# A change to a kernel

A Trainium2 kernel in Tile. Each change is traced through the code before it is run; then its result is given, and at the end why.

## The inputs

From the reference program:

~~~python
D_MODEL = 1024
BATCH = 1
SEQ = 512
DEPTH = 1
GRID_W = 64
CTX_LEN = 256
D_CONV = 1024
CONV_WIDTH = 31
N_HEADS = 8
QK_NOPE = 128
QK_ROPE = 64
V_DIM = 128
Q_LORA = 384
KV_LORA = 256
ROPE_THETA = 10000.0
Q_BLOCK = 128
ATTN_SCALE = (QK_NOPE + QK_ROPE) ** -0.5
D_FF = ((8 * D_MODEL // 3 + 255) // 256) * 256
EPS = 1e-6
_OFF_Q = 2 * D_CONV
_OFF_KV = _OFF_Q + Q_LORA
_OFF_KR = _OFF_KV + KV_LORA
_OFF_GATE = _OFF_KR + QK_ROPE
D_IN = _OFF_GATE + 2 * D_MODEL
kernel_name = "hybrid_conformer_mla_dit_block"
_first_inputs = setup_inputs
_narrow_inputs = setup_inputs
~~~

The reference program's inputs, by name, type and shape:

~~~text
x: float32 [1, 512, 1024]
c: float32 [1, 1024]
ctx: float32 [1, 256, 1024]
c_ctx: float32 [1024]
w_mod: float32 [1, 1024, 6144]
b_mod: float32 [1, 6144]
g_mix: float32 [1, 1024]
g_ffn: float32 [1, 1024]
w_in: float32 [1, 1024, 4800]
g_q: float32 [1, 384]
g_kv: float32 [1, 256]
w_uq: float32 [1, 384, 1536]
w_ukv: float32 [1, 256, 2048]
w_o_mla: float32 [1, 1024, 1024]
w_dw: float32 [1, 31, 1024]
b_dw: float32 [1, 1024]
ln_g: float32 [1, 1024]
ln_b: float32 [1, 1024]
w_pw: float32 [1, 1024, 1024]
w_out: float32 [1, 1024, 1024]
w_13: float32 [1, 1024, 5632]
w_2: float32 [1, 2816, 1024]
g_final: float32 [1024]
~~~

## The kernel

This version passes the check below.

~~~python
import itertools
from contextlib import ExitStack, contextmanager
import numpy as np
import concourse.bass as bass
import concourse.tile as tile
from concourse import mybir
from concourse._compat import with_exitstack
F32 = mybir.dt.float32
F32R = mybir.dt.float32r
AF = mybir.ActivationFunctionType
ALU = mybir.AluOpType
AX = mybir.AxisListType
ET = mybir.EngineType
PSUM = bass.MemoryType.PSUM
P = 128
D = 1024
KD = D // P
S = 512
C = 256
H = 8
TAPS = 31
PAD = TAPS // 2
FF = 2816
KF = FF // P
EPS = 1e-6
TAPS_LATER = 3000
WB = 512
W_BUFS = 6
CONV1 = 18
WK_AT = (0, 4)
MODS = (3, 3, 3)
MCOLS = (2, 4, 7)
POOL_TILES = (0, 2, 4)
CTX_LATER = 150
PE_KC = (2, 2, 2, 2, 2, 2, 2, 2)
WARM = (34, 9, 3)
SCALE = (128 + 64) ** -0.5
VEC = {}
_off = 0
for _n, _w in (("c", 8), ("cc", 8), ("b_mod", 48), ("g_mix", 8), ("g_ffn", 8), ("g_q", 3), ("g_kv", 2),
               ("b_dw", 8), ("ln_g", 8), ("ln_b", 8), ("g_final", 8), ("w_dw", 8 * TAPS)):
    VEC[_n] = (_off, _off + _w)
    _off += _w
NVEC = _off
@with_exitstack
def block_kernel(ctx: ExitStack, tc: tile.TileContext, I, out):
    nc = tc.nc
    pe, act, dve, pool, sp = nc.tensor, nc.scalar, nc.vector, nc.gpsimd, nc.sync
    cp = ctx.enter_context(tc.tile_pool(name="cp", bufs=1))
    wp = ctx.enter_context(tc.tile_pool(name="wp", bufs=3))
    ap = ctx.enter_context(tc.tile_pool(name="ap", bufs=61))
    tp = ctx.enter_context(tc.tile_pool(name="tp", bufs=3))
    sm = ctx.enter_context(tc.tile_pool(name="sm", bufs=4))
    bp = ctx.enter_context(tc.tile_pool(name="bp", bufs=4))
    pp = ctx.enter_context(tc.tile_pool(name="pp", bufs=1, space=PSUM))
    count = [0]
    def nm(s):
        count[0] += 1
        return f"{s}{count[0]}"
    @contextmanager
    def later(offset):
        tc.cur_priority += offset
        yield
        tc.cur_priority -= offset
    def slot(dt=F32, n=512):
        return ap.tile([P, n], dt, tag="act", name=nm("a"))
    def temp(n=512, dt=F32):
        return tp.tile([P, n], dt, tag="tmp", name=nm("t"))
    def small(n, tag="sm"):
        return sm.tile([P, n], F32, tag=f"{tag}{n}", name=nm("s"))
    def pair():
        return (bp.tile([P, 512], F32R, tag="ph", name=nm("ph"), bufs=3),
                bp.tile([P, 512], F32R, tag="pl", name=nm("pl"), bufs=3))
    def split_scaled(src, hi, lo):
        act.activation(hi, src, AF.Copy, scale=SCALE)
        dve.scalar_tensor_tensor(out=lo, in0=src, scalar=SCALE, in1=hi.bitcast(F32), op0=ALU.mult, op1=ALU.subtract)
    def split(src, hi, lo):
        act.copy(hi, src)
        dve.tensor_tensor(out=lo, in0=src, in1=hi.bitcast(F32), op=ALU.subtract)
    def load_w(src, n=1024):
        raw = wp.tile([P, n], F32, tag="wr", name=nm("wr"))
        sp.dma_start(out=raw, in_=src)
        return raw
    def w_slots(n):
        return tuple([wp.tile([P, WB], F32R, tag=t, name=nm(t), bufs=W_BUFS)[:, 0:min(WB, n - a)] for a in range(0, n, WB)]
                     for t in ("wh", "wl"))
    def wc(tiles, o, n=P):
        return tiles[o // WB][:, o % WB:o % WB + n]
    def w_hi(w, raw):
        for i, h in enumerate(w[0]):
            act.copy(h, raw[:, i * WB:i * WB + h.shape[-1]])
    def w_lo(w, raw):
        for i, (h, l) in enumerate(zip(*w)):
            dve.tensor_tensor(out=l, in0=raw[:, i * WB:i * WB + h.shape[-1]], in1=h.bitcast(F32), op=ALU.subtract)
    def split_w(raw, n=1024):
        w = w_slots(n)
        w_hi(w, raw)
        w_lo(w, raw)
        return w
    def wtile(src, n=1024):
        return split_w(load_w(src, n), n)
    def mm3(ps, wh, wl, ah, al, first, last):
        pe.matmul(ps, lhsT=wh, rhs=ah, start=first, stop=False)
        pe.matmul(ps, lhsT=wh, rhs=al, start=False, stop=False)
        pe.matmul(ps, lhsT=wl, rhs=ah, start=False, stop=last)
    def gemm(ps, w, acts, sl=slice(None)):
        wh, wl = w
        n = len(acts)
        for k, (ah, al) in enumerate(acts):
            mm3(ps, wc(wh, k * P), wc(wl, k * P), ah[:, sl], al[:, sl], k == 0, k == n - 1)
    vec = cp.tile([P, NVEC], F32, name="vec")
    sp.dma_start(out=vec, in_=I["vec"])
    cst = cp.tile([P, 768], F32, name="cst")
    rope_t, ident, stackm = cst[:, 0:512], cst[:, 512:640], cst[:, 640:768]
    def v(name, i=None, n=1):
        a, b = VEC[name]
        return vec[:, a:b] if i is None else vec[:, a + i:a + i + n]
    ones = cp.tile([P, P], F32, name="ones")
    dve.memset(ones, 1.0)
    mhalf = cp.tile([P, 4], F32, name="mhalf")
    dve.memset(mhalf, -0.5)
    mean_m = cp.tile([P, P], F32, name="mean_m")
    dve.memset(mean_m, 1.0 / D)
    sc = cp.tile([P, 16], F32, name="sc")
    act.activation(sc, vec[:, 0:16], AF.Silu)
    bm1 = cp.tile([P, 16], F32, name="bm1")
    dve.tensor_scalar(out=bm1[:, 0:8], in0=v("b_mod", 8, 8), scalar1=1.0, scalar2=None, op0=ALU.add)
    dve.tensor_scalar(out=bm1[:, 8:16], in0=v("b_mod", 32, 8), scalar1=1.0, scalar2=None, op0=ALU.add)
    wdw = cp.tile([P, KD * TAPS], F32, name="wdw")
    dve.tensor_scalar(out=wdw, in0=v("w_dw"), scalar1=0.5, scalar2=None, op0=ALU.mult)
    modc = cp.tile([P, 32], F32, name="modc")
    def rstd_cols(ps, n, nb):
        var = small(nb, "var")
        dve.tensor_scalar(out=var, in0=ps, scalar1=1.0 / n, scalar2=EPS, op0=ALU.mult, op1=ALU.add)
        r = small(nb, "rst")
        pool.tensor_tensor(out=r, in0=var, in1=mhalf[:, 0:nb], op=ALU.pow)
        return r
    def spread(r, nb, psp):
        dg = temp(nb * P)
        dve.tensor_tensor(
            out=dg.rearrange("p (b j) -> p b j", b=nb),
            in0=ident.unsqueeze(1).to_broadcast([P, nb, P]),
            in1=r.unsqueeze(2).to_broadcast([P, nb, P]), op=ALU.mult)
        bc = psp(nb * P)
        pe.matmul(bc, lhsT=ones, rhs=dg, start=True, stop=True)
        return bc
    def colsum(ps, sq, nb, first, last):
        for b in range(nb):
            pe.matmul(ps[:, b:b + 1], lhsT=sq[:, b * P:(b + 1) * P], rhs=ones[:, 0:1],
                      start=first and b == 0, stop=last and b == nb - 1)
    def ps_x(n=512):
        return pp.tile([P, 512], F32, tag="x", name=nm("px"), bufs=4)[:, 0:n]
    def ps_s():
        return pp.tile([P, 1024], F32, tag="s", name=nm("ps"), bufs=2)
    hx = [(slot(F32R), slot(F32R)) for _ in range(KD)]
    def wide():
        return bp.tile([P, 768], F32, tag="p", name=nm("p"))
    def mod_steps(c, after, acc):
        acc += [slot(), slot()]
        for kc in range(8):
            for e in range(2):
                md = wide()[:, 0:512]
                dve.tensor_copy(out=md[:, 0:1], in_=after[:, 0:1])
                sp.dma_start(out=md, in_=I["w_mod25"][c, kc, :, e * 512:e * 512 + 512])
                if kc:
                    dve.scalar_tensor_tensor(out=acc[e], in0=md, scalar=sc[:, kc:kc + 1], in1=acc[e], op0=ALU.mult, op1=ALU.add)
                else:
                    dve.tensor_scalar(out=acc[e], in0=md, scalar1=sc[:, kc:kc + 1], scalar2=None, op0=ALU.mult)
                yield
    def mod_chunk(c, after):
        acc = []
        pump(mod_steps(c, after, acc), 99)
        return acc
    def mod_cols(c, acc):
        ps = ps_x(8)
        for i in range(8):
            pe.matmul(ps[:, i:i + 1], lhsT=acc[i // 4][:, (i % 4) * P:(i % 4 + 1) * P], rhs=ones[:, 0:1], start=True, stop=True)
        col = modc[:, c * 8:c * 8 + 8]
        dve.tensor_tensor(out=col, in0=ps, in1=bm1[:, 8:16] if c == 2 else v("b_mod", 16 + c * 8, 8), op=ALU.add)
        if c == 0:
            dve.tensor_scalar(out=col, in0=col, scalar1=0.5, scalar2=None, op0=ALU.mult)
        elif c == 2:
            dve.tensor_tensor(out=col, in0=col, in1=v("g_ffn", 0, 8), op=ALU.mult)
    xs, mods, wq, hcs, mcs = [], [], [], [], []
    def load_mod(k):
        t = [slot() for _ in range(4)]
        for j in range(4):
            sp.dma_start(out=t[j], in_=I["w_mod01"][k, :, 2 * j:2 * j + 2, :])
        mods.append(t)
        t = wide()
        sp.dma_start(out=t, in_=I["w_q"][k])
        wq.append(t)
    ab = (ps_s(), ps_s())
    accx = [ab[j // 2][:, (j % 2) * 512:(j % 2) * 512 + 512] for j in range(4)] + [ps_x(), ps_x()]
    tiny = ps_x
    def token_rstd(srcs, n):
        nb = n // P
        ssq = slot(n=n)
        for k in range(KD):
            sq = ssq if k == 0 else temp(n)
            act.activation(sq, srcs[k], AF.Square)
            if k:
                dve.tensor_tensor(out=ssq, in0=ssq, in1=sq, op=ALU.add)
        st = tiny(nb)
        colsum(st, ssq, nb, True, True)
        bc = spread(rstd_cols(st, D, nb), nb, tiny)
        r = slot(n=n)
        act.copy(r, bc)
        return r
    def modulated(src, bc, ss, hi, lo, n):
        t = temp(n)
        dve.scalar_tensor_tensor(out=t, in0=src, scalar=ss[:, 1:2], in1=bc, op0=ALU.mult, op1=ALU.mult)
        act.activation(hi, t, AF.Identity, bias=ss[:, 0:1])
        dve.scalar_tensor_tensor(out=lo, in0=t, scalar=ss[:, 0:1], in1=hi.bitcast(F32), op0=ALU.add, op1=ALU.subtract)
    def slab(k, kc):
        return mods[k][kc // 2][:, (kc % 2) * 256:(kc % 2) * 256 + 256]
    gm, sss = [], {}
    def gemv(k, a, b):
        if a == 0:
            gm.append(bp.tile([P, 512], F32, tag="ph", name=nm("gm"), bufs=3)[:, 0:256] if PE_KC[k] < 8 else None)
        for kc in range(a, min(b, 8 - PE_KC[k])):
            if kc == 0:
                dve.tensor_scalar(out=gm[k], in0=slab(k, kc), scalar1=sc[:, kc:kc + 1], scalar2=None, op0=ALU.mult)
            else:
                dve.scalar_tensor_tensor(out=gm[k], in0=slab(k, kc), scalar=sc[:, kc:kc + 1],
                                         in1=gm[k], op0=ALU.mult, op1=ALU.add)
    def mod_sum(k, m=None, n=0):
        ps = tiny(2)
        for j in range(2):
            ops = [(slab(k, kc), sc[:, kc:kc + 1]) for kc in range(8 - n, 8)]
            if m is not None:
                ops.append((m, ones[:, 0:1]))
            for i, (l, r) in enumerate(ops):
                pe.matmul(ps[:, j:j + 1], lhsT=l[:, j * P:(j + 1) * P], rhs=r, start=i == 0, stop=i == len(ops) - 1)
        return ps
    def warm(n):
        ps = tiny(P)
        for _ in range(n):
            pe.matmul(ps, lhsT=ones, rhs=ones, start=True, stop=True)
    def shift_scale(k, ps):
        ss = small(2, "ss")
        dve.tensor_scalar(out=ss[:, 0:1], in0=ps[:, 0:1], scalar1=v("b_mod", k), scalar2=None, op0=ALU.add)
        dve.tensor_scalar(out=ss[:, 1:2], in0=ps[:, 1:2], scalar1=bm1[:, k:k + 1], scalar2=v("g_mix", k),
                          op0=ALU.add, op1=ALU.mult)
        return ss
    def ctx_scale(k, a, b):
        for kc in range(a, b):
            act.activation(slab(k, kc), slab(k, kc), AF.Copy, scale=sc[:, 8 + kc:9 + kc])
    def ctx_sum(k):
        md = mods[k]
        for i, j in ((0, 1), (2, 3), (0, 2)):
            pool.tensor_tensor(out=md[i], in0=md[i], in1=md[j], op=ALU.add)
        if k % 2 == 0:
            mcs.append(slot())
        pool.tensor_tensor(out=mcs[-1][:, k % 2 * 256:k % 2 * 256 + 256], in0=md[0][:, 0:256], in1=md[0][:, 256:512], op=ALU.add)
    kva, qa, kvac, cw = [], [], [], []
    conv, o_t = [None] * KD, [None] * H
    def mm_steps(ps, w, acts):
        wh, wl = w
        n = len(acts)
        for k, (ah, al) in enumerate(acts):
            a_, b_ = wc(wh, k * P), wc(wl, k * P)
            for i, (l, r) in enumerate(((a_, ah), (a_, al), (b_, ah))):
                pe.matmul(ps, lhsT=l, rhs=r, start=k == 0 and i == 0, stop=k == n - 1 and i == 2)
                yield
    def conv_steps(i, wg=None, wa=None):
        u = bp.tile([P, S + 2 * PAD], F32, tag="u", name=nm("u"), bufs=4)
        yield u
        ps = ps_x()
        yield from mm_steps(ps, wg or wtile(I["w_in"][3 + KD + i]), hx)
        sg = temp()
        act.activation(sg, ps, AF.Tanh, scale=0.5)
        ps = ps_x()
        yield from mm_steps(ps, wa or wtile(I["w_in"][3 + i]), hx)
        pool.memset(u[:, 0:PAD], 0.0)
        pool.memset(u[:, PAD + S:], 0.0)
        dve.scalar_tensor_tensor(out=u[:, PAD:PAD + S], in0=sg, scalar=1.0, in1=ps, op0=ALU.add, op1=ALU.mult)
    def pump(it, n):
        for _ in range(n):
            if next(it, it) is it:
                break
    def conv_gemm(i):
        it = conv_steps(i)
        u = next(it)
        pump(it, 99)
        return u
    def conv_taps(i, u):
        a = slot()
        conv[i] = a
        for j in range(TAPS):
            wcol = wdw[:, i * TAPS + j:i * TAPS + j + 1]
            if j == 0:
                (pool if i in POOL_TILES else dve).tensor_scalar(
                    out=a, in0=u[:, 0:S], scalar1=wcol, scalar2=v("b_dw", i), op0=ALU.mult, op1=ALU.add)
            elif i in POOL_TILES:
                t = bp.tile([P, S], F32, tag="tap", name=nm("tap"), bufs=1)
                pool.tensor_tensor(out=t, in0=u[:, j:j + S], in1=wcol.to_broadcast([P, S]), op=ALU.mult)
                pool.tensor_tensor(out=a, in0=a, in1=t, op=ALU.add)
            else:
                dve.scalar_tensor_tensor(out=a, in0=u[:, j:j + S], scalar=wcol, in1=a, op0=ALU.mult, op1=ALU.add)
    def evac(ps, n=512):
        h, l = slot(F32R), slot(F32R)
        split(ps, h, l)
        return h, l
    vt = {}
    def prep_v(wh, wl, g):
        tiles = []
        for j in range(3):
            ps = ps_x()
            for b in range(2):
                tb = 2 * j + b
                for k in range(2):
                    ah, al = kva[k] if tb < 4 else kvac[k]
                    o = (tb if tb < 4 else tb - 4) * P
                    dst = ps[:, b * 256:(b + 1) * 256]
                    rh, rl = wc(wh, k * 256, 256), wc(wl, k * 256, 256)
                    pe.matmul(dst, lhsT=ah[:, o:o + P], rhs=rh, start=k == 0, stop=False)
                    pe.matmul(dst, lhsT=ah[:, o:o + P], rhs=rl, start=False, stop=False)
                    pe.matmul(dst, lhsT=al[:, o:o + P], rhs=rh, start=False, stop=k == 1)
            tiles.append(evac(ps))
        vt[g] = tiles
    kt = {}
    def prep_kx(wh, wl):
        ps = ps_x()
        for k in range(2):
            o = 768 + k * P
            mm3(ps, wc(wh, o), wc(wl, o), kva[k][0], kva[k][1], k == 0, k == 1)
        return evac(ps)
    def prep_kc(wh, wl, h, kx):
        ps = ps_x(C)
        for k in range(2):
            o = 768 + k * P
            mm3(ps, wc(wh, o), wc(wl, o), kvac[k][0], kvac[k][1], k == 0, k == 1)
        kc = slot(F32R)
        split(ps, kc[:, 0:C], kc[:, C:2 * C])
        kt[h] = (kx, (kc[:, 0:C], kc[:, C:2 * C]))
    qt = {}
    def prep_q(wh, wl, h):
        ps = ps_x()
        for k in range(3):
            o = k * 256 + P
            mm3(ps, wc(wh, o), wc(wl, o), qa[k][0], qa[k][1], k == 0, k == 2)
        t = temp()
        dve.tensor_tensor(out=t, in0=ps, in1=rope_t, op=ALU.mult)
        ps = ps_x()
        for k in range(3):
            o = k * 256
            mm3(ps, wc(wh, o), wc(wl, o), qa[k][0], qa[k][1], k == 0, k == 2)
        qn = slot(F32R), slot(F32R)
        split_scaled(ps, *qn)
        ps = ps_x()
        pe.matmul(ps, lhsT=stackm, rhs=t, start=True, stop=True)
        qs = slot(F32R)
        act.activation(qs, ps, AF.Copy, scale=SCALE)
        dve.scalar_tensor_tensor(out=qs[64:128, :], in0=ps[64:128, :], scalar=SCALE, in1=qs[64:128, :].bitcast(F32),
                                 op0=ALU.mult, op1=ALU.subtract)
        qt[h] = (qn, qs)
    def prep(h):
        w = wtile(I["w_uq"][h])
        prep_q(*w, h)
        prep_kc(*w, h, prep_kx(*w))
        if h % 2 == 0:
            prep_v(*wtile(I["w_uv"][h // 2], 512), h // 2)
    def scores(h, qb):
        (qh, ql), qs = qt[h]
        (kxh, kxl), (kch, kcl) = kt[h]
        s = ps_s()
        q0 = qb * P
        for i, (l, rx_, rc_) in enumerate((
                (qh, kxh, kch), (qh, kxl, kcl), (ql, kxh, kch),
                (qs, krh, krc[:, 0:C]), (qs, krl, krc[:, C:2 * C]))):
            pe.matmul(s[:, 0:512], lhsT=l[:, q0:q0 + P], rhs=rx_, start=i == 0, stop=i == 4)
            pe.matmul(s[:, 512:768], lhsT=l[:, q0:q0 + P], rhs=rc_, start=i == 0, stop=i == 4)
        nmx = small(1, "nmx")
        dve.reduce_max(nmx, s[:, 0:768], axis=AX.X, negate=True)
        p = wide()
        den = small(1, "den")
        act.activation(p, s[:, 0:768], AF.Exp, bias=nmx, accum_out=den)
        r = small(1, "r")
        dve.reciprocal(r, den)
        act.activation(p, p, AF.Copy, scale=r)
        return p
    def attend(h, ps_):
        g, e = h // 2, h % 2
        po = ps_x()
        for kb in range(6):
            pt = ps_x()
            for qb in range(4):
                pe.transpose(pt[:, qb * P:(qb + 1) * P], ps_[qb][:, kb * P:(kb + 1) * P], ident)
            ph, pl = pair()
            split(pt, ph, pl)
            vh, vl = vt[g][kb // 2]
            o = (kb % 2) * 256 + e * P
            mm3(po, vh[:, o:o + P], vl[:, o:o + P], ph, pl, kb == 0, kb == 5)
        a = slot()
        act.copy(a, po)
        o_t[h] = a
    def conv_tile(i):
        u = conv_gemm(i)
        with later(TAPS_LATER):
            conv_taps(i, u)
    def gate_w(i, after=None):
        raw = wp.tile([P, D], F32, tag="wr", name=nm("wr"))
        if after is not None:
            act.copy(raw[:, 0:1], after[:, 0:1])
        sp.dma_start(out=raw, in_=I["w_in"][i])
        return split_w(raw)
    def gate(i, after=None, w=None):
        w = w or gate_w(i, after)
        ps = ps_x()
        gemm(ps, w, hx)
        t = slot()
        act.activation(t, ps, AF.Tanh, scale=0.5)
        return t
    sg_mla = [None] * KD
    def gate_mla(i, after=None, w=None):
        sg_mla[i] = gate(19 + KD + i, after, w)
    with tc.manual_schedule(engines={ET.PE, ET.DVE, ET.Activation, ET.Pool, ET.SP}):
        for k in range(KD):
            t = slot()
            sp.dma_start(out=t, in_=I["xT"][:, k, :])
            xs.append(t)
        load_mod(0)
        sp.dma_start(out=cst, in_=I["cst"])
        load_mod(1)
        load_mod(2)
        load_mod(3)
        ssq = slot()
        for k in range(KD):
            sq = ssq if k == 0 else temp()
            act.activation(sq, xs[k], AF.Square)
            if k:
                dve.tensor_tensor(out=ssq, in0=ssq, in1=sq, op=ALU.add)
        warm(WARM[0])
        st = tiny(4)
        colsum(st, ssq, 4, True, True)
        warm(WARM[1])
        w = w_slots(768)
        w_hi(w, wq[0])
        gemv(0, 0, 2)
        r = rstd_cols(st, D, 4)
        gemv(0, 2, 5)
        bc = spread(r, 4, tiny)
        gemv(0, 5, 8)
        rx = slot()
        act.copy(rx, bc)
        ps = mod_sum(0, gm[0], PE_KC[0])
        warm(WARM[2])
        w_lo(w, wq[0])
        for k in range(KD):
            nxt = k + 1 < KD
            if k + 4 < KD:
                load_mod(k + 4)
            if k == 1:
                cs = [slot() for _ in range(4)]
                for j in range(4):
                    sp.dma_start(out=cs[j], in_=I["ctxT"][:, j, :])
                ctxs = [cs[i // 2][:, (i % 2) * C:(i % 2) * C + C] for i in range(KD)]
            if k == 4:
                load_c = [load_w(I["w_in"][3 + o]) for o in (KD, 0, KD + 1, 1)]
            ctx_scale(k, 0, 3)
            if nxt:
                gemv(k + 1, 0, 3)
                w2 = w_slots(768)
                w_hi(w2, wq[k + 1])
            ss = shift_scale(k, ps)
            hh, hl = hx[k]
            t = temp()
            dve.scalar_tensor_tensor(out=t, in0=xs[k], scalar=ss[:, 1:2], in1=rx, op0=ALU.mult, op1=ALU.mult)
            act.activation(hh, t, AF.Identity, bias=ss[:, 0:1])
            if nxt:
                gemv(k + 1, 3, 5)
            dve.scalar_tensor_tensor(out=hl, in0=t, scalar=ss[:, 0:1], in1=hh.bitcast(F32), op0=ALU.add, op1=ALU.subtract)
            if nxt:
                gemv(k + 1, 5, 8)
                w_lo(w2, wq[k + 1])
            if k >= KD - 2:
                cw.append(split_w(load_c[k - KD + 2]))
            ctx_scale(k, 3, 8)
            ctx_sum(k)
            for j in range(6):
                pe.matmul(accx[j], lhsT=wc(w[0], j * P), rhs=hh, start=k == 0, stop=False)
            if nxt:
                ps = mod_sum(k + 1, gm[k + 1], PE_KC[k + 1])
            for j in range(6):
                pe.matmul(accx[j], lhsT=wc(w[1], j * P), rhs=hh, start=False, stop=False)
            for j in range(6):
                pe.matmul(accx[j], lhsT=wc(w[0], j * P), rhs=hl, start=False, stop=k == KD - 1)
            if nxt:
                w = w2
        def squares(srcs, n):
            o = []
            for p_ in srcs:
                sq = slot(n=n)
                act.activation(sq, p_, AF.Square)
                o.append(sq)
            return o
        def added(o):
            for sq in o[1:]:
                dve.tensor_tensor(out=o[0], in0=o[0], in1=sq, op=ALU.add)
            return o[0]
        def sums(ssq, n):
            st = tiny(n // P)
            colsum(st, ssq, n // P, True, True)
            return st
        def diag(r, n):
            dg = slot(n=n)
            dve.tensor_tensor(
                out=dg.rearrange("p (b j) -> p b j", b=n // P),
                in0=ident.unsqueeze(1).to_broadcast([P, n // P, P]),
                in1=r.unsqueeze(2).to_broadcast([P, n // P, P]), op=ALU.mult)
            return dg
        def bcast(dg, n):
            bc = tiny(n)
            pe.matmul(bc, lhsT=ones, rhs=dg, start=True, stop=True)
            o = slot(n=n)
            act.copy(o, bc)
            return o
        def latent_t(srcs, g, bc, dst, n):
            ts = []
            for i, s_ in enumerate(srcs):
                t = slot(n=n)
                dve.scalar_tensor_tensor(out=t, in0=s_, scalar=v(g, i), in1=bc, op0=ALU.mult, op1=ALU.mult)
                act.copy(dst[i][0], t)
                ts.append(t)
            return ts
        def latent_lo(ts, dst):
            for i, t in enumerate(ts):
                dve.tensor_tensor(out=dst[i][1], in0=t, in1=dst[i][0].bitcast(F32), op=ALU.subtract)
        for n_, lst in ((2, kva), (3, qa)):
            for _ in range(n_):
                lst.append((slot(F32R), slot(F32R)))
        krh, krl = slot(F32R), slot(F32R)
        krc = slot(F32R)
        for _ in range(2):
            h_ = slot(F32R)
            kvac.append((h_[:, 0:C], h_[:, C:2 * C]))
        def ctx_mods(a, b):
            for k in range(a, b):
                m = mcs[k // 2][:, k % 2 * 256:k % 2 * 256 + 256]
                for j in range(2):
                    pe.matmul(pm[:, j * 8 + k:j * 8 + k + 1], lhsT=m[:, j * P:(j + 1) * P], rhs=ones[:, 0:1], start=True, stop=True)
        misc = tiny()
        st_kv, st_q, st_c, st_c2, pm = misc[:, 0:4], misc[:, 4:8], misc[:, 8:10], misc[:, 10:12], misc[:, 16:32]
        steps = conv_steps(0, cw[0], cw[1])
        u0 = next(steps)
        pump(steps, 5)
        tk = slot()
        dve.tensor_tensor(out=tk, in0=accx[4], in1=rope_t, op=ALU.mult)
        pk = accx[4]
        pe.matmul(pk, lhsT=stackm, rhs=tk, start=True, stop=True)
        kq = squares(accx[2:4], S)
        qq = squares([accx[5], accx[0], accx[1]], S)
        q2 = slot()
        act.copy(q2, accx[5])
        act.copy(krh, pk)
        cw += [w_slots(D)]
        w_hi(cw[2], load_c[2])
        cq = squares(ctxs, C)
        colsum(st_kv, added(kq), 4, True, True)
        r_kv = rstd_cols(st_kv, 256, 4)
        pump(steps, 6)
        colsum(st_q, added(qq), 4, True, True)
        dve.tensor_tensor(out=krl, in0=pk, in1=krh.bitcast(F32), op=ALU.subtract)
        dg_kv = diag(r_kv, S)
        r_q = rstd_cols(st_q, 384, 4)
        for sq in cq[1:]:
            pool.tensor_tensor(out=cq[0], in0=cq[0], in1=sq, op=ALU.add)
        pump(steps, 8)
        bc_kv = bcast(dg_kv, S)
        dg_q = diag(r_q, S)
        pump(steps, 5)
        w_lo(cw[2], load_c[2])
        latent_lo(latent_t(accx[2:4], "g_kv", bc_kv, kva, S), kva)
        bc_q = bcast(dg_q, S)
        ctx_mods(0, 4)
        pump(steps, 5)
        ctx_mods(4, 8)
        load_w8 = [load_w(I["w_in"][1]), load_w(I["w_in"][2]), load_w(I["w_uq"][0]), load_w(I["w_in"][0]),
                   load_w(I["w_uv"][0], 512)]
        tq = latent_t([accx[0], accx[1], q2], "g_q", bc_q, qa, S)
        pump(steps, 2)
        colsum(st_c, cq[0], 2, True, True)
        r_c = rstd_cols(st_c, D, 2)
        ssc = small(16, "ssc")
        dve.tensor_tensor(out=ssc[:, 0:8], in0=pm[:, 0:8], in1=v("b_mod", 0, 8), op=ALU.add)
        dve.tensor_tensor(out=ssc[:, 8:16], in0=pm[:, 8:16], in1=bm1[:, 0:8], op=ALU.add)
        dve.tensor_tensor(out=ssc[:, 8:16], in0=ssc[:, 8:16], in1=v("g_mix", 0, 8), op=ALU.mult)
        dg_c = diag(r_c, C)
        latent_lo(tq, qa)
        cw += [split_w(load_c[3])]
        pump(steps, 10)
        rc = bcast(dg_c, C)
        pump(steps, 99)
        steps = conv_steps(1, cw[2], cw[3])
        u1 = next(steps)
        pump(steps, 24)
        ts, wk = [], []
        for k in range(KD + 1):
            if k < KD:
                t = temp(C)
                dve.scalar_tensor_tensor(out=t, in0=ctxs[k], scalar=ssc[:, 8 + k:9 + k], in1=rc, op0=ALU.mult, op1=ALU.mult)
                hc = slot(F32R)
                hcs.append((hc[:, 0:C], hc[:, C:2 * C]))
                act.activation(hcs[k][0], t, AF.Identity, bias=ssc[:, k:k + 1])
                ts.append(t)
            if k:
                dve.scalar_tensor_tensor(out=hcs[k - 1][1], in0=ts[k - 1], scalar=ssc[:, k - 1:k], in1=hcs[k - 1][0].bitcast(F32),
                                         op0=ALU.add, op1=ALU.subtract)
            if k in WK_AT:
                wk.append(split_w(load_w8[len(wk)]))
        pump(steps, CONV1)
        pkv = ps_x()
        for j in range(2):
            gemm(pkv[:, j * C:(j + 1) * C], wk[j], hcs)
        wu = split_w(load_w8[2])
        kq = squares([pkv[:, 0:C], pkv[:, C:2 * C]], C)
        pump(steps, 5)
        colsum(st_c2, added(kq), 2, True, True)
        r_c2 = rstd_cols(st_c2, 256, 2)
        wkr = split_w(load_w8[3])
        dg_c = diag(r_c2, C)
        pump(steps, 99)
        prep_q(*wu, 0)
        bc_c = bcast(dg_c, C)
        pkr = ps_x(C)
        gemm(pkr, wkr, hcs)
        latent_lo(latent_t([pkv[:, 0:C], pkv[:, C:2 * C]], "g_kv", bc_c, kvac, C), kvac)
        wv = split_w(load_w8[4], 512)
        kx = prep_kx(*wu)
        split(pkr, krc[:, 0:C], krc[:, C:2 * C])
        prep_kc(*wu, 0, kx)
        prep_v(*wv, 0)
    with later(TAPS_LATER):
        conv_taps(0, u0)
        conv_taps(1, u1)
    for h in range(H):
        pr = [scores(h, qb) for qb in range(4)]
        if h < 6:
            conv_tile(h + 2)
        if h + 1 < H:
            prep(h + 1)
        if h == 6:
            gate_mla(0, o_t[4])
        if h == 7:
            gate_mla(1, o_t[5])
            gate_mla(2, o_t[5])
        attend(h, pr)
    for i in range(3, KD):
        gate_mla(i, o_t[6])
    if True:
        maccs = [[], [], []]
        mods_it = itertools.chain(*(mod_steps(i, o_t[7], maccs[i]) for i in range(3)))
        tot = slot()
        for i in range(1, KD):
            dve.tensor_tensor(out=tot, in0=conv[0] if i == 1 else tot, in1=conv[i], op=ALU.add)
        sg_conv = [gate(19 + i, o_t[6]) for i in range(2)]
        mean = ps_x()
        pe.matmul(mean, lhsT=mean_m, rhs=tot, start=True, stop=True)
        ssq = slot()
        for i in range(KD):
            dve.tensor_tensor(out=conv[i], in0=conv[i], in1=mean, op=ALU.subtract)
            sq = temp() if i else ssq
            act.activation(sq, conv[i], AF.Square)
            if i:
                dve.tensor_tensor(out=ssq, in0=ssq, in1=sq, op=ALU.add)
        for i in range(2, 7):
            sg_conv.append(gate(19 + i, o_t[6]))
            pump(mods_it, MODS[0])
        st = ps_x(4)
        colsum(st, ssq, 4, True, True)
        sg_conv.append(gate(19 + 7, o_t[6]))
        oa = []
        for h in range(H):
            a, b = slot(F32R), slot(F32R)
            split(o_t[h], a, b)
            oa.append((a, b))
        bc = spread(rstd_cols(st, D, 4), 4, ps_x)
        yc = []
        for i in range(KD):
            dve.tensor_tensor(out=conv[i], in0=conv[i], in1=bc, op=ALU.mult)
            t = temp()
            act.activation(t, conv[i], AF.Silu, bias=v("ln_b", i), scale=v("ln_g", i))
            a, b = slot(F32R), slot(F32R)
            split(t, a, b)
            yc.append((a, b))
        m1 = []
        for i in range(KD):
            w = wtile(I["w_o"][i])
            ps = ps_x()
            gemm(ps, w, oa)
            dve.scalar_tensor_tensor(out=sg_mla[i], in0=sg_mla[i], scalar=1.0, in1=ps, op0=ALU.add, op1=ALU.mult)
            m1.append(sg_mla[i])
            pump(mods_it, MODS[1])
        mg = []
        for i in range(KD):
            w = wtile(I["w_pw"][i])
            ps = ps_x()
            gemm(ps, w, yc)
            t = sg_conv[i]
            dve.scalar_tensor_tensor(out=t, in0=t, scalar=1.0, in1=ps, op0=ALU.add, op1=ALU.mult)
            dve.tensor_tensor(out=t, in0=t, in1=m1[i], op=ALU.add)
            a, b = slot(F32R), slot(F32R)
            split(t, a, b)
            mg.append((a, b))
            pump(mods_it, MODS[2])
            if i in MCOLS:
                mod_cols(MCOLS.index(i), maccs[MCOLS.index(i)])
        HALF = (slice(0, 256), slice(256, 512))
        x2 = []
        sq2 = slot()
        ssqs = [sq2[:, 0:256], sq2[:, 256:512]]
        def out_tile(i, ps, sl, hf):
            dve.scalar_tensor_tensor(out=x2[i][:, sl], in0=ps, scalar=modc[:, i:i + 1], in1=x2[i][:, sl], op0=ALU.mult, op1=ALU.add)
            for q in hf:
                sq = temp(256)
                act.activation(sq, x2[i][:, HALF[q]], AF.Square)
                if i == 0:
                    dve.tensor_copy(out=ssqs[q], in_=sq)
                else:
                    dve.tensor_tensor(out=ssqs[q], in0=ssqs[q], in1=sq, op=ALU.add)
        for i in range(KD):
            t = slot() if i < 5 else bp.tile([P, S + 2 * PAD], F32, tag="u", name=nm("x2"), bufs=4)[:, 0:S]
            act.copy(t[:, 0:1], m1[0][:, 0:1])
            sp.dma_start(out=t, in_=I["xT"][:, i, :])
            x2.append(t)
        last = []
        for i in range(KD):
            w = wtile(I["w_out"][i])
            if i < 6:
                ps = ps_x()
                gemm(ps, w, mg)
                out_tile(i, ps, slice(0, 512), (0, 1))
            else:
                last.append((i, w))
        hx2 = [(slot(F32R), slot(F32R)) for _ in range(KD)]
        def norm2(q, st):
            sl = HALF[q]
            bc = spread(rstd_cols(st, D, 2), 2, ps_x)
            for k in range(KD):
                t = temp(256)
                sh, gs = modc[:, 8 + k:9 + k], modc[:, 16 + k:17 + k]
                dve.scalar_tensor_tensor(out=t, in0=x2[k][:, sl], scalar=gs, in1=bc, op0=ALU.mult, op1=ALU.mult)
                hh, hl = hx2[k]
                act.activation(hh[:, sl], t, AF.Identity, bias=sh)
                dve.scalar_tensor_tensor(out=hl[:, sl], in0=t, scalar=sh, in1=hh[:, sl].bitcast(F32), op0=ALU.add, op1=ALU.subtract)
        def last_tile(j, q):
            i, w = last[j]
            ps = ps_x(256)
            gemm(ps, w, mg, HALF[q])
            out_tile(i, ps, HALF[q], (q,))
        def row_sums(q):
            st = ps_x(2)
            colsum(st, ssqs[q], 2, True, True)
            return st
        last_tile(0, 0)
        last_tile(1, 0)
        last_tile(0, 1)
        st = row_sums(0)
        last_tile(1, 1)
        norm2(0, st)
        gt = []
        def glu(pa, pb):
            a = temp()
            act.activation(a, pa, AF.Silu)
            t = temp()
            dve.tensor_tensor(out=t, in0=pb, in1=a, op=ALU.mult)
            h, l = pair() if len(gt) >= KF - 3 else (slot(F32R), slot(F32R))
            split(t, h, l)
            gt.append((h, l))
        w = [wtile(I["w_13"][0]), wtile(I["w_13"][KF])]
        ps = ps_s()
        pab = [ps[:, 0:512], ps[:, 512:1024]]
        for q in range(2):
            for k in range(KD):
                for j in range(2):
                    mm3(pab[j][:, HALF[q]], wc(w[j][0], k * P), wc(w[j][1], k * P),
                        hx2[k][0][:, HALF[q]], hx2[k][1][:, HALF[q]], k == 0, k == KD - 1)
                if q == 0 and k == 2:
                    st = row_sums(1)
                if q == 0 and k == 6:
                    norm2(1, st)
        glu(*pab)
        for j in range(1, KF):
            ps = ps_s()
            pab = [ps[:, 0:512], ps[:, 512:1024]]
            for e, o in enumerate((j, KF + j)):
                w = wtile(I["w_13"][o])
                gemm(pab[e], w, hx2)
            glu(*pab)
            if j == 4:
                macc = mod_chunk(3, x2[0])
            if j == 14:
                mod_cols(3, macc)
        sq2 = slot()
        ssqs = [sq2[:, 0:256], sq2[:, 256:512]]
        PARTS = ((0, 8), (8, 16), (16, 22))
        def ff_tile(i, ps, sl, hf):
            dve.scalar_tensor_tensor(out=x2[i][:, sl], in0=ps, scalar=modc[:, 24 + i:25 + i], in1=x2[i][:, sl], op0=ALU.mult, op1=ALU.add)
            for q in hf:
                sq = temp(256)
                act.activation(sq, x2[i][:, HALF[q]], AF.Square)
                if i == 0:
                    dve.tensor_copy(out=ssqs[q], in_=sq)
                else:
                    dve.tensor_tensor(out=ssqs[q], in0=ssqs[q], in1=sq, op=ALU.add)
        def final(q):
            sl = HALF[q]
            st = ps_x(2)
            colsum(st, ssqs[q], 2, True, True)
            bc = spread(rstd_cols(st, D, 2), 2, ps_x)
            for k in range(KD):
                t = slot(n=256)
                dve.scalar_tensor_tensor(out=t, in0=x2[k][:, sl], scalar=v("g_final", k), in1=bc, op0=ALU.mult, op1=ALU.mult)
                sp.dma_start(out=out[k, :, sl], in_=t)
        def w_2(i):
            return [wtile(I["w_2"][i, :, a * P:b * P], (b - a) * P) for a, b in PARTS]
        def w2_gemm(ps, ws, sl, hooks={}):
            for (a, b), (wh, wl) in zip(PARTS, ws):
                for k in range(a, b):
                    if k in hooks:
                        hooks[k]()
                    o = (k - a) * P
                    mm3(ps, wc(wh, o), wc(wl, o), gt[k][0][:, sl], gt[k][1][:, sl], k == 0, k == KF - 1)
        for i in range(KD - 1):
            ps = ps_x()
            w2_gemm(ps, w_2(i), slice(0, 512))
            ff_tile(i, ps, slice(0, 512), (0, 1))
        ws = w_2(KD - 1)
        i = KD - 1
        st, dg, xg = [None, None], [None, None], [slot() for _ in range(KD)]
        def f_part(q):
            st[q] = ps_x(2)
            colsum(st[q], ssqs[q], 2, True, False)
        def f_sum(q, sq):
            colsum(st[q], sq, 2, False, True)
            r = rstd_cols(st[q], D, 2)
            dg[q] = temp(256)
            dve.tensor_tensor(
                out=dg[q].rearrange("p (b j) -> p b j", b=2),
                in0=ident.unsqueeze(1).to_broadcast([P, 2, P]),
                in1=r.unsqueeze(2).to_broadcast([P, 2, P]), op=ALU.mult)
        def f_out(q):
            sl = HALF[q]
            bc = ps_x(256)
            pe.matmul(bc, lhsT=ones, rhs=dg[q], start=True, stop=True)
            for k in range(0, KD, 2):
                t = slot()
                for e in range(2):
                    dve.tensor_tensor(out=t[:, HALF[e]], in0=xg[k + e][:, sl], in1=bc, op=ALU.mult)
                if k < KD - 2:
                    sp.dma_start(out=out[k:k + 2, :, sl].rearrange("k p s -> p k s"), in_=t.rearrange("p (k s) -> p k s", k=2))
                else:
                    for e in range(2):
                        sp.dma_start(out=out[k + e, :, sl], in_=t[:, HALF[e]])
        def f_tile(ps, q):
            sl = HALF[q]
            dve.scalar_tensor_tensor(out=x2[i][:, sl], in0=ps, scalar=modc[:, 24 + i:25 + i], in1=x2[i][:, sl], op0=ALU.mult, op1=ALU.add)
            sq = temp(256)
            act.activation(sq, x2[i][:, sl], AF.Square)
            act.activation(xg[i][:, sl], x2[i][:, sl], AF.Copy, scale=v("g_final", i))
            return sq
        with tc.manual_schedule(engines={ET.PE, ET.DVE, ET.Activation, ET.Pool}):
            ps = ps_x(256)
            w2_gemm(ps, ws, HALF[0])
            sq = f_tile(ps, 0)
            for k in range(KD - 1):
                act.activation(xg[k], x2[k], AF.Copy, scale=v("g_final", k))
            ps = ps_x(256)
            w2_gemm(ps, ws, HALF[1], {1: lambda: f_part(0), 4: lambda: f_sum(0, sq), 11: lambda: f_out(0), 18: lambda: f_part(1)})
            f_sum(1, f_tile(ps, 1))
            f_out(1)
def _rope_consts():
    f32 = np.float32
    t = np.arange(S)
    inv = (f32(10000.0) ** (-np.arange(0, 32, 2, dtype=f32) / f32(32))).astype(f32)
    tab = np.zeros((P, 768), f32)
    for r in range(64):
        pos = (t // 64 if r < 32 else t % 64).astype(f32)
        ang = (pos * inv[r % 16]).astype(f32)
        tab[r, :S] = np.cos(ang)
        tab[64 + r, :S] = -np.sin(ang) if r % 32 < 16 else np.sin(ang)
    tab[:, 512:640] = np.eye(P, dtype=f32)
    i = np.arange(P)
    tab[:, 640:768] = (i[:, None] % 64 == i[None, :] % 64).astype(f32)
    return tab
def _cols(a):
    a = np.asarray(a).reshape(-1, P)
    return a.T
def _tiles(w):
    k, n = w.shape
    return np.ascontiguousarray(w.reshape(k // P, P, n // P, P).transpose(2, 1, 0, 3)).reshape(n // P, P, k)
def _layout(i):
    i = {n: np.asarray(a) for n, a in i.items()}
    swap = np.arange(64).reshape(2, 2, 16)[:, ::-1].reshape(64)
    w_in = i["w_in"][0]
    a, g, q, kv, kr, gc, gm = np.split(w_in, [1024, 2048, 2432, 2688, 2752, 3776], axis=1)
    krs = np.concatenate([kr, kr[:, swap]], axis=1)
    w_q = np.concatenate([q[:, :256], kv, krs, q[:, 256:]], axis=1)
    uq = i["w_uq"][0].reshape(3, P, H, 192)
    uq = np.concatenate([uq, uq[..., 128 + swap]], axis=-1)
    ukv = i["w_ukv"][0].reshape(2, P, H, 2, P)
    uq = uq.transpose(2, 1, 0, 3).reshape(H, P, 768)
    uk = ukv[:, :, :, 0].transpose(2, 1, 0, 3).reshape(H, P, 256)
    mod = i["w_mod"][0].reshape(KD, P, 6, KD, P)
    o = {
        "xT": i["x"][0].T.reshape(KD, P, S).transpose(1, 0, 2),
        "ctxT": i["ctx"][0].T.reshape(4, 2, P, C).transpose(2, 0, 1, 3).reshape(P, 4, 2 * C),
        "cst": _rope_consts(),
        "vec": np.concatenate([
            _cols(i["c"]), _cols(i["c_ctx"]), _cols(i["b_mod"]), _cols(i["g_mix"]), _cols(i["g_ffn"]),
            _cols(i["g_q"]), _cols(i["g_kv"]), _cols(i["b_dw"]), _cols(i["ln_g"]), _cols(i["ln_b"]),
            _cols(i["g_final"]),
            i["w_dw"][0].reshape(TAPS, KD, P).transpose(2, 1, 0).reshape(P, KD * TAPS)], axis=1),
        "w_mod01": mod[:, :, 0:2].transpose(3, 1, 0, 2, 4).reshape(KD, P, KD, 256),
        "w_mod25": mod[:, :, 2:6].transpose(2, 0, 1, 3, 4).reshape(4, KD, P, D),
        "w_q": w_q.reshape(KD, P, 768),
        "w_in": _tiles(np.concatenate([kr, kr, kv, a, g, gc, gm], axis=1)),
        "w_uq": np.concatenate([uq, uk], axis=2),
        "w_uv": ukv[:, :, :, 1].reshape(2, P, 4, 256).transpose(2, 1, 0, 3).reshape(4, P, 512),
        "w_o": _tiles(i["w_o_mla"][0]),
        "w_pw": _tiles(i["w_pw"][0]),
        "w_out": _tiles(i["w_out"][0]),
        "w_13": _tiles(i["w_13"][0]),
        "w_2": _tiles(i["w_2"][0]),
    }
    return {n: np.ascontiguousarray(x) for n, x in o.items()}
SHAPES = {
    "xT": (P, KD, S), "ctxT": (P, 4, 2 * C), "cst": (P, 768), "vec": (P, NVEC),
    "w_mod01": (KD, P, KD, 256), "w_mod25": (4, KD, P, D), "w_q": (KD, P, 768), "w_in": (35, P, D),
    "w_uq": (H, P, D), "w_uv": (4, P, 512), "w_o": (KD, P, D), "w_pw": (KD, P, D), "w_out": (KD, P, D),
    "w_13": (2 * KF, P, D), "w_2": (KD, P, FF),
}
def program():
    import concourse.bacc as bacc
    nc = bacc.Bacc("TRN2", target_bir_lowering=False, num_devices=1)
    ins = {n: nc.dram_tensor(f"in_{n}_dram", s, F32, kind="ExternalInput").ap() for n, s in SHAPES.items()}
    out = nc.dram_tensor("out_0_dram", (KD, P, S), F32, kind="ExternalOutput").ap()
    with tile.TileContext(nc) as tc:
        block_kernel(tc, ins, out)
    return nc
def kernel(**inputs):
    from concourse.bass_utils import run_bass_kernel_spmd
    arrays = {f"in_{n}_dram": a for n, a in _layout(inputs).items()}
    r = run_bass_kernel_spmd(program(), [arrays], core_ids=[0])
    got = r.results[0]["out_0_dram"]
    return np.ascontiguousarray(got.reshape(D, S).T).reshape(1, S, D)
~~~

## The check

Each version is built for the chip and then run in the instruction-level simulator with its race detector on. The run must end, and the outputs must be finite and agree with the reference within bounds. A version can fail by a data race, a semaphore race, a deadlock, NaN or inf, wrong values, a read of memory that it has not written, or a refusal by the build. The simulator fills memory that was never written with NaN and refuses most reads of bytes that still belong to an earlier tile. Tile gives a tile its slot at its first write; tiles of one tag take their slots in the order in which the code first writes them, while other ready work may be reordered; a deadlock over slots is found when the kernel is built.

## Change 1, to the kernel above

~~~diff
--- before.py
+++ after.py
@@ -25,6 +25,8 @@
 EPS = 1e-6
 TAPS_LATER = 3000
 WB = 512
+NB0 = 2
+NB1 = 7
 W_BUFS = 6
 CONV1 = 18
 WK_AT = (0, 4)
@@ -89,9 +91,9 @@
     def w_hi(w, raw):
         for i, h in enumerate(w[0]):
             act.copy(h, raw[:, i * WB:i * WB + h.shape[-1]])
-    def w_lo(w, raw):
+    def w_lo(w, raw, eng=None):
         for i, (h, l) in enumerate(zip(*w)):
-            dve.tensor_tensor(out=l, in0=raw[:, i * WB:i * WB + h.shape[-1]], in1=h.bitcast(F32), op=ALU.subtract)
+            (eng or dve).tensor_tensor(out=l, in0=raw[:, i * WB:i * WB + h.shape[-1]], in1=h.bitcast(F32), op=ALU.subtract)
     def split_w(raw, n=1024):
         w = w_slots(n)
         w_hi(w, raw)
@@ -573,9 +575,9 @@
         w_lo(cw[2], load_c[2])
         latent_lo(latent_t(accx[2:4], "g_kv", bc_kv, kva, S), kva)
         bc_q = bcast(dg_q, S)
-        ctx_mods(0, 4)
-        pump(steps, 5)
-        ctx_mods(4, 8)
+        for k in range(0, KD, 2):
+            ctx_mods(k, k + 2)
+            pump(steps, 3)
         load_w8 = [load_w(I["w_in"][1]), load_w(I["w_in"][2]), load_w(I["w_uq"][0]), load_w(I["w_in"][0]),
                    load_w(I["w_uv"][0], 512)]
         tq = latent_t([accx[0], accx[1], q2], "g_q", bc_q, qa, S)
@@ -724,41 +726,12 @@
             act.copy(t[:, 0:1], m1[0][:, 0:1])
             sp.dma_start(out=t, in_=I["xT"][:, i, :])
             x2.append(t)
-        last = []
-        for i in range(KD):
-            w = wtile(I["w_out"][i])
-            if i < 6:
-                ps = ps_x()
-                gemm(ps, w, mg)
-                out_tile(i, ps, slice(0, 512), (0, 1))
-            else:
-                last.append((i, w))
+        for i in range(5):
+            ps = ps_x()
+            gemm(ps, wtile(I["w_out"][i]), mg)
+            out_tile(i, ps, slice(0, 512), (0, 1))
+        wo = {i: wtile(I["w_out"][i]) for i in (5, 6, 7)}
         hx2 = [(slot(F32R), slot(F32R)) for _ in range(KD)]
-        def norm2(q, st):
-            sl = HALF[q]
-            bc = spread(rstd_cols(st, D, 2), 2, ps_x)
-            for k in range(KD):
-                t = temp(256)
-                sh, gs = modc[:, 8 + k:9 + k], modc[:, 16 + k:17 + k]
-                dve.scalar_tensor_tensor(out=t, in0=x2[k][:, sl], scalar=gs, in1=bc, op0=ALU.mult, op1=ALU.mult)
-                hh, hl = hx2[k]
-                act.activation(hh[:, sl], t, AF.Identity, bias=sh)
-                dve.scalar_tensor_tensor(out=hl[:, sl], in0=t, scalar=sh, in1=hh[:, sl].bitcast(F32), op0=ALU.add, op1=ALU.subtract)
-        def last_tile(j, q):
-            i, w = last[j]
-            ps = ps_x(256)
-            gemm(ps, w, mg, HALF[q])
-            out_tile(i, ps, HALF[q], (q,))
-        def row_sums(q):
-            st = ps_x(2)
-            colsum(st, ssqs[q], 2, True, True)
-            return st
-        last_tile(0, 0)
-        last_tile(1, 0)
-        last_tile(0, 1)
-        st = row_sums(0)
-        last_tile(1, 1)
-        norm2(0, st)
         gt = []
         def glu(pa, pb):
             a = temp()
@@ -768,20 +741,103 @@
             h, l = pair() if len(gt) >= KF - 3 else (slot(F32R), slot(F32R))
             split(t, h, l)
             gt.append((h, l))
-        w = [wtile(I["w_13"][0]), wtile(I["w_13"][KF])]
-        ps = ps_s()
-        pab = [ps[:, 0:512], ps[:, 512:1024]]
-        for q in range(2):
+        def half(i, q, hooks={}):
+            ps = ps_x(256)
+            wh, wl = wo[i]
+            for k in range(KD):
+                if k in hooks:
+                    hooks[k]()
+                mm3(ps, wc(wh, k * P), wc(wl, k * P), mg[k][0][:, HALF[q]], mg[k][1][:, HALF[q]], k == 0, k == KD - 1)
+            return ps
+        def half_out(i, q, ps):
+            sl = HALF[q]
+            dve.scalar_tensor_tensor(out=x2[i][:, sl], in0=ps, scalar=modc[:, i:i + 1], in1=x2[i][:, sl], op0=ALU.mult, op1=ALU.add)
+            sq = temp(256)
+            act.activation(sq, x2[i][:, sl], AF.Square)
+            if i < 7:
+                dve.tensor_tensor(out=ssqs[q], in0=ssqs[q], in1=sq, op=ALU.add)
+            return sq
+        st, bcs, dgs, sq7 = [None, None], [None, None], [None, None], [None, None]
+        def n_part(q):
+            st[q] = ps_x(2)
+            colsum(st[q], ssqs[q], 2, True, False)
+        def n_sum(q):
+            colsum(st[q], sq7[q], 2, False, True)
+        def n_diag(q, r):
+            dgs[q] = temp(256)
+            dve.tensor_tensor(
+                out=dgs[q].rearrange("p (b j) -> p b j", b=2),
+                in0=ident.unsqueeze(1).to_broadcast([P, 2, P]),
+                in1=r.unsqueeze(2).to_broadcast([P, 2, P]), op=ALU.mult)
+        def n_bcast(q):
+            bcs[q] = ps_x(256)
+            pe.matmul(bcs[q], lhsT=ones, rhs=dgs[q], start=True, stop=True)
+        pend = []
+        def n_lo():
+            if pend:
+                q, k, t = pend.pop()
+                hh, hl = hx2[k]
+                dve.scalar_tensor_tensor(out=hl[:, HALF[q]], in0=t, scalar=modc[:, 8 + k:9 + k], in1=hh[:, HALF[q]].bitcast(F32),
+                                         op0=ALU.add, op1=ALU.subtract)
+        def n_hx(q, *ks):
+            sl = HALF[q]
+            for k in ks:
+                t = temp(256)
+                dve.scalar_tensor_tensor(out=t, in0=x2[k][:, sl], scalar=modc[:, 16 + k:17 + k], in1=bcs[q], op0=ALU.mult, op1=ALU.mult)
+                act.activation(hx2[k][0][:, sl], t, AF.Identity, bias=modc[:, 8 + k:9 + k])
+                n_lo()
+                pend.append((q, k, t))
+        def mm_half(ps, w, k, q):
+            mm3(ps[:, HALF[q]], wc(w[0], k * P), wc(w[1], k * P), hx2[k][0][:, HALF[q]], hx2[k][1][:, HALF[q]], k == 0, k == KD - 1)
+        raw = [load_w(I["w_13"][j]) for j in (0, KF, 1)]
+        w13 = [w_slots(D) for _ in range(3)]
+        with tc.manual_schedule(engines={ET.PE, ET.DVE, ET.Activation, ET.Pool}):
+            half_out(5, 0, half(5, 0))
+            half_out(6, 0, half(6, 0))
+            ps = half(7, 0, {6: lambda: n_part(0)})
+            sq7[0] = half_out(7, 0, ps)
+            ps = half(5, 1, {4: lambda: n_sum(0)})
+            r = rstd_cols(st[0], D, 2)
+            n_diag(0, r)
+            half_out(5, 1, ps)
+            w_hi(w13[0], raw[0])
+            w_lo(w13[0], raw[0], pool)
+            ps = half(6, 1, {NB0: lambda: n_bcast(0)})
+            n_hx(0, 0, 1)
+            half_out(6, 1, ps)
+            w_hi(w13[1], raw[1])
+            w_lo(w13[1], raw[1], pool)
+            n_hx(0, 2, 3)
+            ps = half(7, 1, {6: lambda: n_part(1)})
+            sq7[1] = half_out(7, 1, ps)
+            n_hx(0, 4, 5)
+            pa = ps_s()
+            pb = ps_s()
+            for k in range(KD):
+                if k == 4:
+                    n_sum(1)
+                    r = rstd_cols(st[1], D, 2)
+                    w_hi(w13[2], raw[2])
+                    w_lo(w13[2], raw[2], pool)
+                    n_hx(0, 6, 7)
+                    n_diag(1, r)
+                if k == NB1:
+                    n_bcast(1)
+                for j in range(2):
+                    mm_half(pa[:, j * 512:j * 512 + 512], w13[j], k, 0)
+            n_hx(1, *range(KD))
+            n_lo()
+            for k in range(KD):
+                mm_half(pb, w13[2], k, 0)
             for k in range(KD):
                 for j in range(2):
-                    mm3(pab[j][:, HALF[q]], wc(w[j][0], k * P), wc(w[j][1], k * P),
-                        hx2[k][0][:, HALF[q]], hx2[k][1][:, HALF[q]], k == 0, k == KD - 1)
-                if q == 0 and k == 2:
-                    st = row_sums(1)
-                if q == 0 and k == 6:
-                    norm2(1, st)
-        glu(*pab)
-        for j in range(1, KF):
+                    mm_half(pa[:, j * 512:j * 512 + 512], w13[j], k, 1)
+            for k in range(KD):
+                mm_half(pb, w13[2], k, 1)
+        glu(pa[:, 0:512], pa[:, 512:1024])
+        gemm(pb[:, 512:1024], wtile(I["w_13"][KF + 1]), hx2)
+        glu(pb[:, 0:512], pb[:, 512:1024])
+        for j in range(2, KF):
             ps = ps_s()
             pab = [ps[:, 0:512], ps[:, 512:1024]]
             for e, o in enumerate((j, KF + j)):
~~~

### Trace

1. The diff, in order.
   - New constants `NB0 = 2`, `NB1 = 7`.
   - `w_lo` gains `eng`, so the `wl` subtract may run on Pool.
   - `ctx_mods` is issued in four pairs, each followed by `pump(steps, 3)`. It touches the `misc` bank and a tag `x` conv bank.
   - The `w_out` loop covers tiles 0..4. Tiles 5, 6, 7 go to `wo` (tags `wr`, `wh`, `wl`).
   - `norm2`, `last_tile`, `row_sums` and their calls are removed.
   - New helpers are `half`, `half_out`, `n_part`, `n_sum`, `n_diag`, `n_bcast`, `n_lo`, `n_hx`, `mm_half`. They use tags `x` and `tmp`, and the `hx2` tiles.
   - New `raw` (3 `wr`) and `w13` (6 `wh`, 6 `wl`).
   - A manual schedule over PE, DVE, Activation and Pool uses `pa`, `pb` from tag `s`. The plain FFN loop then starts at j = 2.

2. `w_lo` on Pool: are its operands legal? `raw`, `h` and `l` are all SBUF, and subtract is a two-input elementwise operation. The Trainium skill's PSUM page bars GpSimd from PSUM only, and no PSUM operand appears here. This closes.

3. The `ctx_mods` hunk. `conv_steps` yields `u` and then 24 + 24 = 48 matmul yields. The pumps before the final 99 are 5, 6, 8, 5, then 12 in place of 5, then 2 and 10. That makes 48 in place of 41. Does a tail get lost? At 48 every matmul is issued, and `pump(steps, 99)` runs the two memsets and the DVE product. `u0` is read only by `conv_taps` afterwards. The `pm` matmuls are single start/stop writes in the `misc` bank. A start clears bits, not data, and `st_kv` and `st_q` are already complete. For tag `x`, accx[4] is last read by `krl`, accx[5] by `act.copy(q2, accx[5])`, and the `bc` tiles of the two `bcast` calls by their `act.copy`, all issued before these pumps, so the second conv bank has room. This closes.

4. Weight slots. `wo` fills 3 × 2 = 6 `wh` and 6 `wl`, exactly `W_BUFS`. `w13[0]` is first written by `w_hi(w13[0], raw[0])`, issued after `half(5, 1)`, the last reader of `wo[5]`. `w13[1]` follows `half(6, 1)`. `w13[2]` is written at k == 4, after `half(7, 1)`. The PE queue ahead of each does not need the new slots. The three `wr` slots are freed by the splits of `wo`. No cycle appears.

5. Tag `x` inside the block, 4 banks. half(5,0), half(6,0), half(7,0) and st[0] use four. half(5,1) reuses the first, which `half_out(5,0)` has drained. half(6,1) reuses the second. `n_bcast(0)` takes the bank of half(7,0). half(7,1) follows, after st[0] is read by `rstd_cols`. st[1] takes the bank of half(5,1), whose `half_out` is issued earlier. bcs[1] at k = 7 finds bcs[0], half(7,1) and st[1] with their DVE readers issued. No deadlock is found.

6. Accumulation in st[q]. `colsum(st[q], ssqs[q], 2, True, False)` starts only at b = 0. Column 1 finds a clear bit and overwrites. `n_sum` adds with start=False to both columns. The matmuls of `half` between them go to another bank, so no start clears these bits; this is the zero-region rule on the Trainium skill's PSUM page. ssqs[q] holds tiles 0..4 from `out_tile` and 5, 6 from `half_out`. Tile 7 comes through sq7[q]. The sum is complete.

7. The pa/pb banks. Half 0 of each bank finishes k = 0..7 before the half-1 start at k = 0. Clearing the bits of a finished half leaves its data. `pb[:, 512:1024]` is another bank. This closes.

8. Tag `tmp`, 3 slots. After `sq7[1]` is written, t4 is written while t3 is pending, so three are live. t3 is released by the `n_lo` after t4's activation, then t5 enters. t6 needs sq7[1] released by `n_sum(1)`. PE reaches that after k = 0..3, which need lo tiles 0..3, and lo3 is issued in `n_hx(0, 4, 5)`. No cycle so far.

9. The delayed lo writes. `n_hx` issues, per k, the product t, the hi activation, then `n_lo()` for the previous entry, then `pend.append((q, k, t))`. By hand:
   - `n_hx(0, 0, 1)`: writes hi0, hi1, lo0; pending 1.
   - `n_hx(0, 2, 3)`: writes lo1, lo2; pending 3.
   - `n_hx(0, 4, 5)`: writes lo3, lo4; pending 5.
   - at k == 4, `n_hx(0, 6, 7)`: writes lo5, lo6; pending (0, 7).

10. Are all lo tiles written before `mm_half(..., k, 0)` reads them? `mm_half` passes `hx2[k][1][:, HALF[0]]`, and `mm3` reads it in `pe.matmul(ps, lhsT=wh, rhs=al, start=False, stop=False)`. Trips 0..3 read lo0..lo3, written in step 9. Trip 4 reads lo4, trip 5 reads lo5 and trip 6 reads lo6, all issued before. Trip 7 runs `n_bcast(1)` and then reads `hx2[7][1][:, 0:256]`. Its only writer is the pending entry (0, 7).

11. Where is that entry popped? The next `n_lo` call sits inside `n_hx(1, *range(KD))`, printed after the k loop, in its first trip. Between `n_hx(0, 6, 7)` and trip 7 there are only `n_diag(1, r)`, `n_bcast(1)` and matmuls. `n_diag` does not call `n_lo`. So in traced order both j trips read lo7 before any write to that tile. Dependencies follow that order: no earlier write exists to wait for, and the later write is ordered after the read.

12. Could hx2[7][1] hold valid bytes anyway? It is a fresh `slot(F32R)` from `hx2 = [...]`, and nothing else under that name writes it. Its tag `act` slot comes only with its first write, which is issued later. The read therefore meets bytes never written for this tile, or those of an earlier `act` tile. `pb` for half 0 is issued after `n_hx(1, ...)`, so only `pa` is hit.

13. Other places. `hx2` half 1 is flushed by the explicit `n_lo()` before its readers. The modc columns 8..23 come from `mod_cols(1)` and `mod_cols(2)` in the `mg` loop. For j = 1, `w13[2]` holds `w_13[1]` and the gemm uses `w_13[KF + 1]`, matching the pair. These hold.

14. Weighing. The one fault found is certain on every schedule: trip k = 7 reads `hx2[7][1][:, 0:256]` ahead of its only write. The forecast is a refused read of memory not yet written for that tile. A NaN in `pa`, or a build complaint about a tile without a slot, are lesser alternatives.

Verdict before the run: it reads memory that it has not written, or goes out of bounds (chance of passing: 4 in 100).

### Result

The version read memory that it had not written, or went out of bounds.

~~~text
RuntimeError: Attempt to read data for sbuf tensor a1381_5946 (id: 1172) accessed memory that's potentially conflicting with
  - a1084_4679 (line 68, id: 903)
~~~

## Trying a fix

Steps 10 to 12 found this: tensor a1381_5946 is likely `hx2[7][1]`, read before `n_lo` pops (0, 7), over bytes of the earlier tile a1084_4679. The repair flushes that entry between `n_hx(0, 6, 7)` and trip 7.

~~~diff
--- before.py
+++ after.py
@@ -821,4 +821,5 @@
                     w_lo(w13[2], raw[2], pool)
                     n_hx(0, 6, 7)
+                    n_lo()
                     n_diag(1, r)
                 if k == NB1:
~~~

The added `n_lo()` writes lo7 at k == 4, ahead of trip 7, and leaves `pend` empty; the first `n_lo` inside `n_hx(1, *range(KD))` then does nothing. Its t7 is released before `n_diag(1, r)` takes a `tmp` slot, so slot pressure falls. It waits only for hi7, whose chain needs none of the `mm_half` matmuls of trips 4 to 7. The remaining risk is a slot deadlock or race in the rest of the schedule that the first fault hid. Chance of passing: 90 in 100.

The patched version passed the check.

The pass confirms that flushing entry (0, 7) in trip 4 closes the fault and that no second fault lay behind it for the check; the patched version was not run on a chip. This is a cure. It keeps the whole change and gives up one overlap: DVE now waits for hi7 before `n_diag(1, r)`. A flush in trip 7, ahead of `n_bcast(1)`, would also precede the read.

## Why change 1 failed

Tile derives dependencies from the order of accesses in the kernel's code, so a read placed ahead of the first write of its bytes has no producer to wait for. Before the change, `norm2(0, st)` wrote every high and low half 0 ahead of the matmuls that read them. A chip would be harmed too: `pa` would sum whatever bytes the slot held (not run).

The trace in hindsight. Steps 9 to 12 decided it. Step 8 is false in "t6 needs sq7[1] released by `n_sum(1)`": at t6 the live `tmp` tiles are at most sq7[1] and t5, because lo4 has already released t4, so at least one of the three slots is free. Its finding of no cycle stands. Step 12 left open never-written bytes or an earlier tile's; the message shows an earlier tile's. The pass of the patched version also leaves no fault for the check in the `tmp`, `x` and weight slots or in the regrouped pumps.

To carry over. When a change delays a write through a pending list, replay the list by hand and check that every entry, the last one too, is flushed before the first read of the bytes that it writes, not merely before the next batch.
